# A change to a kernel

A Trainium2 kernel in raw Bass. Each change is traced through the code before it is run; then its result is given, and at the end why.

## The inputs

From the reference program:

~~~python
D_MODEL = 1024
BATCH = 1
SEQ = 1024
DEPTH = 1
DEC_BATCH = 8
DEC_SEQ = 4
PAST_LEN = 8192
PAGE_SIZE = 128
SSM_D_INNER = 1536
SSM_HEAD_DIM = 64
SSM_HEADS = SSM_D_INNER // SSM_HEAD_DIM
SSM_GROUPS = 4
SSM_HEADS_PER_GROUP = SSM_HEADS // SSM_GROUPS
SSM_STATE = 128
SSM_CONV = 4
SSM_CHUNK = 128
SSM_CONV_DIM = SSM_D_INNER + 2 * SSM_GROUPS * SSM_STATE
GM_WIDTH = 512
GM_GROUPS = 4
GM_GROUP_DIM = GM_WIDTH // GM_GROUPS
GM_CHUNK = 128
IN_DIM = SSM_D_INNER + SSM_CONV_DIM + SSM_HEADS + 2 * GM_WIDTH
MEM_LEN = 256
MEM_HEADS = 4
MEM_HEAD_DIM = D_MODEL // MEM_HEADS
MOE_GROUPS = 4
MOE_EXPERTS_PER_GROUP = 4
MOE_EXPERTS = MOE_GROUPS * MOE_EXPERTS_PER_GROUP
MOE_TOP_K = 2
MOE_D_FF = 512
MOE_BLOCK = 128
NORM_EPS = 1e-6
kernel_name = 'hybrid_ssd_gmlp_hmoe_decode_step'
~~~

## The kernel

This version passes the check below. Parts that the changes do not touch are left out, as marked.

~~~python
from contextlib import ExitStack
import numpy as np
import concourse.bass as bass
import concourse.mybir as mybir
from concourse.alu_op_type import AluOpType as ALU
ACT = mybir.ActivationFunctionType
AX = mybir.AxisListType.X
F32 = mybir.dt.float32
I32 = mybir.dt.int32
U32 = mybir.dt.uint32
F32R = mybir.dt.float32r
P = 128
BANK = 512
D = 1024
SEQ = 1024
NB, LS = 8, 4
NS = NB * LS
T = SEQ + NS
NC = SEQ // P
NT = NC + 1
# ... lines 21 to 34 left out
NE = NG * EPG
FF = 512
FK = FF // P
EPS = 1e-6
# ... lines 39 to 47 left out
    def __init__(self, eng, sem, base=0):
        self.eng, self.sem, self.base, self.n = eng, sem, base, 0
# ... lines 50 to 60 left out
        self.ctx = ExitStack()
        self.names, self.sems, self.n_out = [], [], 0
    def sb(self, name, shape, dt=F32, ctx=None):
        if name in self.names:
            name = f"{name}_{len(self.names)}"
        self.names.append(name)
        return (ctx or self.ctx).enter_context(self.nc.sbuf_tensor(name, list(shape), dt))
# ... lines 68 to 70 left out
    def alias(self, name, shape, at):
        return self.nc.alloc_sbuf_tensor_at(name, list(shape), F32R, offset=at)
    def alias32(self, name, shape, at):
        return self.nc.alloc_sbuf_tensor_at(name, list(shape), F32, offset=at)
# ... lines 75 to 77 left out
    def sem(self, name):
        s = self.nc.alloc_semaphore(name)
        self.sems.append(s)
        return s
    def keep_busy(self, bank, n):
        for _ in range(n):
            self.nc.tensor.matmul(self.psum[:, bank, 0:P], self.ident[:], self.ident[:], start=True, stop=True)
# ... lines 85 to 97 left out
    ps = g.psum
# ... lines 99 to 128 left out
def stage_norm(g, tag, x, gain, dst, tiles, x_dram=None):
    nc, ps = g.nc, g.psum
# ... lines 131 to 135 left out
        ss = g.sb("n_ss", [P, tiles], ctx=ctx)
        ms = g.sb("n_ms", [P, tiles], ctx=ctx)
        rstd = g.sb("n_rstd", [P, tiles], ctx=ctx)
        s_x = g.sem(tag + "_x_loaded")
        s_zero = g.sem(tag + "_x_padded")
        s_sq = g.sem(tag + "_squares")
        s_ms = g.sem(tag + "_means")
# ... lines 143 to 198 left out
    nc.tensor.matmul(out, ah, w_h, start=start, stop=False)
    nc.tensor.matmul(out, ah, w_l, start=False, stop=False)
    return nc.tensor.matmul(out, al, w_h, start=False, stop=stop)
# ... lines 202 to 204 left out
        self.s_w = [g.sem(f"t_w_loaded{i}") for i in range(2)]
        self.w_in = g.d["w_in"][0].rearrange("(k p) n -> p k n", p=P)
    def load(self, sp, q, col):
        sp.dma_start(self.w[:, q], self.w_in[:, :, col]).then_inc(self.s_w[q], 16)
# ... lines 209 to 215 left out
        self.s_x = [g.sem(f"r_x_loaded{i}") for i in range(self.RING)]
# ... lines 217 to 230 left out
        for name, at in VEC.items():
# ... lines 232 to 237 left out
        for dst, name in ((g.dtb[:], "dt_bias"), (g.dskip[:], "d_skip"), (g.lng[:], "gm_ln_g"),
                          (g.lnb[:], "gm_ln_b"), (g.bs[:].rearrange("p g t -> p (g t)"), "gm_bs")):
# ... lines 240 to 242 left out
        src = d["x_prompt"][0][t * P:(t + 1) * P, :] if t < NC else d["x_sample"].rearrange("b t n -> (b t) n")
        sp.dma_start(self.x[0:src.shape[0], q, :], src).then_inc(self.s_x[q], 16)
    def load(self, sp):
        self.load_x(sp, 0)
        sp.dma_start(self.gain, self.g.flat["norm_mix"].partition_broadcast(P)).then_inc(self.s_gain, 16)
        for p in range(DK // 2):
            sp.dma_start(self.w[:, 0, 2 * p:2 * p + 2, :], self.w_in[:, 2 * p:2 * p + 2, COL_V:COL_V + BANK]
                         ).then_inc(self.s_w0[p], 16)
        for t in range(1, self.RING):
            self.load_x(sp, t)
def stage_rows(g, first):
    nc, ps = g.nc, g.psum
# ... lines 255 to 259 left out
    with ExitStack() as ctx:
        wh = g.sb("r_w_high", [P, DK, BANK], F32R, ctx=ctx)
        wl = g.sb("r_w_low", [P, DK, BANK], F32R, ctx=ctx)
# ... lines 263 to 266 left out
        junk = zs[:, 0:2, :].rearrange("p b n -> p (b n)")
# ... lines 268 to 275 left out
        ah, al = g.acs_parts
        s_at, s_ahr, s_alr, s_ast = (g.sem("r_acs_" + n) for n in ("turned", "high", "low", "stored"))
        s_sq, s_ms, s_xr, s_xn, s_tr, s_xz = (g.sem("r_x_" + n) for n in (
            "squared", "mean", "rstd", "normed", "turned", "padded"))
        s_w = [g.sem(f"r_w_loaded{i}") for i in range(2)]
# ... lines 281 to 295 left out
        s_hh, s_hl = g.sem("r_act_high"), g.sem("r_act_low")
        s_wh, s_wl, s_wf = g.sem("r_w_high_ready"), g.sem("r_w_low_ready"), g.sem("r_w_parts_used")
        s_dh, s_dl = g.sem("r_wdt_high_ready"), g.sem("r_wdt_low_ready")
        s_vt, s_stt, s_ve, s_aexp = g.sem("r_vec_turned"), g.sem("r_state_turned"), g.sem("r_vec_read"), g.sem("r_alog_exp")
        s_hr, s_vs = g.sem("r_sample_raw"), g.sem("r_sample_v_stored")
        PW, VB = 4, 5
# ... lines 302 to 475 left out
            def square(t):
                act.wait_ge(first.s_x[t % RING], 16 * (t // RING + 1))
                if t:
                    act.wait_ge(s_sq, t)
                nc.scalar.activation(junk, x[:, t % RING, :], ACT.Square, accum_out=xs[:, t:t + 1]).then_inc(s_sq, 1)
# ... lines 481 to 546 left out
            def normed(t):
                dve.wait_ge(s_xr, t + 1)
                nc.vector.scalar_tensor_tensor(x[:, t % RING, :], x[:, t % RING, :], xs[:, t:t + 1], gr,
                                               ALU.mult, ALU.mult).then_inc(s_xn, 1)
# ... lines 551 to 654 left out
    nc, ps = g.nc, g.psum
# ... lines 656 to 658 left out
        w, s_w = first.w, first.s_w
        wh = g.sb("t_w_high", [P, 2, DK, P], F32R, ctx=ctx)
        wl = g.sb("t_w_low", [P, 2, DK, P], F32R, ctx=ctx)
# ... lines 662 to 670 left out
        s_wh, s_wl = g.sem("t_w_high_ready"), g.sem("t_w_low_ready")
# ... lines 672 to 898 left out
def stage_ssd(g):
    nc, ps = g.nc, g.psum
    hh, hl = g.hT_high, g.hT_low
    w_gate = g.d["w_gate"][0].rearrange("(k p) n -> p k n", p=P)
    XW = R * HD
# ... lines 904 to 922 left out
        y = g.sb("s_y", [P, 2, XW], ctx=ctx)
# ... lines 924 to 926 left out
        junk = g.sb("s_junk", [P, XW], ctx=ctx)
        h = g.sb("s_h", [P, G, XW], ctx=ctx)
        ss = g.sb("s_ss", [P, G], ctx=ctx)
        rs = g.sb("s_rs", [P, G], ctx=ctx)
        wh = g.sb("s_w_high", [P, 2, DK, P], F32R, ctx=ctx)
        wl = g.sb("s_w_low", [P, 2, DK, P], F32R, ctx=ctx)
# ... lines 933 to 935 left out
        s_dl = [g.sem(f"s_sums_loaded{i}") for i in range(2)]
# ... lines 937 to 939 left out
        s_xr, s_e, s_ss, s_yn, s_ye = (g.sem("s_" + x) for x in (
            "x_rows", "exp", "squares", "y_normed", "yT_written"))
        s_mn, s_cbm, s_att, s_y1, s_y2, s_h = (g.sem("s_" + x) for x in (
            "differences_clamped", "cb_masked", "att", "y1", "y2", "h_updated"))
        s_xdd, s_hd, s_y3, s_yz, s_ms, s_rs = (g.sem("s_" + x) for x in (
            "xdd", "h_decayed", "y3", "yz", "mean", "rstd"))
        s_ht, s_ho = g.sem("s_h_turned"), g.sem("s_h_rows_ready")
        s_w = [g.sem(f"s_w_loaded{i}") for i in range(2)]
        s_wh, s_wl = g.sem("s_w_high_ready"), g.sem("s_w_low_ready")
# ... lines 949 to 970 left out
            def load(c, gg):
                x = g.x_scr[c].rearrange("p f t -> p f t")
                sp.dma_start(xin[:, gg, 0:3, :], x[:, 3 * gg:3 * gg + 3, :]).then_inc(s_in[gg], 16)
                sp.dma_start(xin[:, gg, 3:5, :], x[:, XF + gg:CF:G, :]).then_inc(s_in[gg], 16)
# ... lines 975 to 1264 left out
def stage_ssd_sample(g, merge):
    nc, ps, c = g.nc, g.psum, NC
    XW = R * HD
    gain = VEC["ssm_norm"]
    RING, OUTS, PT = 5, 3, 3
    h_in = g.d["state_ssm"][0].rearrange("b (h e) p n -> h (e p) b n", e=P // HD)
    h_out = g.out["ssm_s"].rearrange("b (f p) n -> f p b n", p=P)
    XR, BR, XG, CB, AC, TA, YO, YD = 0, 3, 4, 5, 6, 7, 4, 7
# ... lines 1273 to 1296 left out
        junk = g.sb("q_junk", [P, XW], ctx=ctx)
        ss = g.sb("q_ss", [P, 1], ctx=ctx)
# ... lines 1299 to 1312 left out
        s_y, s_sq, s_ms, s_rs, s_yn, s_yt = (g.sem("q_" + x) for x in (
            "y_chain", "squares", "mean", "rstd", "y_normed", "y_turned"))
# ... lines 1315 to 1317 left out
            def load(u):
                sp.dma_start(h0[:, u % RING], h_in[u]).then_inc(s_h0[u % RING], 16)
# ... lines 1320 to 1522 left out
class MergeIn:
    KT = XF + GMF
    KS = (slice(XF, KT), slice(0, XF))
    def __init__(self, g, at):
        self.g, self.at = g, at
        self.w = g.alias32("m_w", [P, self.KT, P], at)
        self.s_w = [g.sem(f"m_w_loaded{i}") for i in range(2)]
        self.s_yb = [g.sem(f"q_prompt_y_loaded{i}") for i in range(3)]
        self.s_ho = [g.sem(f"q_h_stored{i}") for i in range(3)]
        self.src = [g.d[n][0].rearrange("(k p) n -> p k n", p=P) for n in ("w_b_proj", "w_a_proj")]
    def load(self, sp, f, q):
        sp.dma_start(self.w[:, self.KS[q]], self.src[q][:, :, bass.ds(f * P, P)]).then_inc(self.s_w[q], 16)
def stage_merge(g, first, query_w):
    nc, ps, d = g.nc, g.psum, g.d
    yh, yl = g.y_parts
    uh, ul = g.u_parts
    KT, KS = first.KT, first.KS
# ... lines 1540 to 1542 left out
        wh = g.sb("m_w_high", [P, KT, P], F32R, ctx=ctx)
        wl = g.sb("m_w_low", [P, KT, P], F32R, ctx=ctx)
        gt = g.sb("m_gates", [P, 2, T], ctx=ctx)
        mo = g.sb("m_out", [P, 2, T], ctx=ctx)
        s_w, s_yb, s_ho = first.s_w, first.s_yb, first.s_ho
# ... lines 1548 to 1550 left out
        s_wh, s_wl = g.sem("m_w_high_ready"), g.sem("m_w_low_ready")
# ... lines 1552 to 1671 left out
def stage_out_query(g, x, x_dram, w, qT, qT_at, kv_at, mem):
    nc, ps, d = g.nc, g.psum, g.d
    wv = d["w_out"][0].rearrange("(k p) n -> p k n", p=P)
    wq = d["w_mem_q"][0].rearrange("(k p) n -> p k n", p=P)
    PW, AP_, MB, TB = 4, 3, 4, 6
    TPP = NT // AP_
    QC = P // NS
    with ExitStack() as ctx:
        wh = g.alias("v_w_high", [P, DK, BANK], qT_at + DK * BANK * 4)
        wl = g.alias("v_w_low", [P, DK, BANK], kv_at)
        act_T, al = g.R1T, g.R1_low
        ah = g.sb("v_act_high", [P, DK, T], F32R, ctx=ctx)
        xn = g.sb("v_xn", [P, 2, D], ctx=ctx)
        gr = g.sb("v_gain", [P, D], ctx=ctx)
        ss = g.sb("v_squares", [P, NT], ctx=ctx)
# ... lines 1687 to 1690 left out
        s_w = [[g.sem(f"v_w_loaded{j}_{p}") for p in range(PW)] for j in range(2)]
        s_x, s_gr = g.sem("v_x_loaded"), g.sem("v_gain_loaded")
# ... lines 1693 to 1695 left out
        s_z, s_az, s_mm, s_ad, s_ah, s_al, s_wh, s_wl, s_wf = (g.sem("v_" + n) for n in (
            "x_padded", "act_padded", "product", "added", "act_high", "act_low", "w_high", "w_low", "w_parts_used"))
        s_sq, s_ms, s_rs, s_xn, s_tr, s_hh, s_hl = (g.sem("v_" + n) for n in (
            "squared", "mean", "rstd", "normed", "turned", "h_high", "h_low"))
# ... lines 1700 to 1841 left out
            def square(c):
                act.wait_ge(s_ad, order(1, c) + 1)
                if c >= 2:
                    act.wait_ge(s_tr, c - 1)
                nc.scalar.activation(xn[:, c % 2, :], x[:, c, :], ACT.Square, accum_out=ss[:, c:c + 1]).then_inc(s_sq, 1)
            def h_high(c):
                act.wait_ge(s_tr, c + 1)
                nc.scalar.activation(ah[:, :, cols(c)], turned(c), ACT.Copy).then_inc(s_hh, 1)
# ... lines 1850 to 1904 left out
            def normed(c):
                dve.wait_ge(s_rs, c + 1)
                nc.vector.scalar_tensor_tensor(xn[:, c % 2, :], x[:, c, :], ss[:, c:c + 1], gr[:],
                                               ALU.mult, ALU.mult).then_inc(s_xn, 1)
# ... lines 1909 to 1954 left out
        self.rows = g.alias32("km_rows", [P, MT, D], rows_at)
# ... lines 1956 to 1958 left out
        self.s_gr, self.s_w = g.sem("k_gain_loaded"), g.sem("k_first_w_loaded")
        self.s_sq, self.s_ms, self.s_rs, self.s_xn = (g.sem("k_" + x) for x in ("squared", "mean", "rstd", "normed"))
    def load(self, sp):
        d = self.g.d
        for t in range(MT):
            sp.dma_start(self.rows[:, t, :], d["mem_prompt"][0][t * P:(t + 1) * P, :]).then_inc(self.s_mem[t], 16)
        sp.dma_start(self.gain, self.g.flat["norm_memkv"].partition_broadcast(P)).then_inc(self.s_gr, 16)
        wk = d["w_mem_k"][0].rearrange("(k p) n -> p k n", p=P)
        for p in range(self.EARLY):
            sp.dma_start(self.w[:, p], wk[:, 2 * p:2 * p + 2, 0:BANK]).then_inc(self.s_w, 16)
def stage_memory(g, kT, vr, first):
    nc, ps, d = g.nc, g.psum, g.d
    wkv = [d[n][0].rearrange("(k p) n -> p k n", p=P) for n in ("w_mem_k", "w_mem_v")]
    KT, PB, RING, PW = 0, 4, 4, 4
# ... lines 1973 to 2019 left out
            def product(n):
                j, t = n // MT, n % MT
                pe.wait_ge(s_ml, min(n + 1, MT))
                if n >= 4:
                    pe.wait_ge(s_ev, n - 3)
                for k in range(DK):
                    if t == 0 and k % 2 == 0:
                        pe.wait_ge(s_wl, PW * j + k // 2 + 1)
                    mm = matmul3(nc, ps[:, PB + n % 4, :], mh[:, k, t * P:(t + 1) * P], ml_[:, k, t * P:(t + 1) * P],
                                 wh[:, j % 2, k, :], wl[:, j % 2, k, :], k == 0, k == DK - 1)
                mm.then_inc(s_mm, 1)
# ... lines 2031 to 2094 left out
def stage_attention(g, qT, kT, vr, oT, mem_o):
# ... lines 2096 to 2100 left out
    with ExitStack() as ctx:
# ... lines 2102 to 2125 left out
            def load(ring, src, n, sem):
                sp.dma_start(ring[:, n % 2], src[n].rearrange("(t p) n -> p t n", p=P)).then_inc(sem[n % 2], 16)
# ... lines 2128 to 2235 left out
        def _(act):
            def exp(m):
                for i in range(2):
# ... lines 2239 to 2241 left out
                    nc.scalar.activation(pr[:, m % 2, i, :], ps[:, S + m % 2, i * ML:(i + 1) * ML], ACT.Exp,
                                         bias=nb[:, m % 2, i:i + 1], scale=SCALE,
                                         accum_out=sm[:, m % 2, i:i + 1]).then_inc(s_e, 1)
# ... lines 2245 to 2254 left out
            def sample_exp(n):
                act.wait_ge(t_nb, n + 1)
                nc.scalar.activation(prs[:], ps[:, SS, 0:ML], ACT.Exp, bias=st[:, 1:2], scale=SCALE,
                                     accum_out=st[:, 2:3]).then_inc(t_e, 1)
# ... lines 2259 to 2270 left out
        def _(dve):
# ... lines 2272 to 2277 left out
            def normed(m):
                q = m % 2
                dve.wait_ge(s_e, 2 * m + 2)
                nc.vector.reciprocal(ri[:, q, :], sm[:, q, :]).then_inc(s_ri, 1)
                dve.wait_ge(s_ri, m + 1)
                nc.vector.tensor_tensor(pr[:, q], pr[:, q], last(ri[:, q, :], ML), ALU.mult).then_inc(s_pn, 1)
# ... lines 2284 to 2332 left out
def stage_o_router(g, act_T, w, x, m):
    nc, ps, d = g.nc, g.psum, g.d
    NR = NG + NE
    PW, MB, TQ, LG, PR, CN, TB = 4, 4, 4, 6, 7, 0, 1
# ... lines 2337 to 2341 left out
    with ExitStack() as ctx:
        wh = g.sb("o_w_high", [P, DK, BANK], F32R, ctx=ctx)
        wl = g.sb("o_w_low", [P, DK, BANK], F32R, ctx=ctx)
        ah = g.sb("o_act_high", [P, DK, TP], F32R, ctx=ctx)
        al = g.R1_low
# ... lines 2347 to 2349 left out
        ss = g.sb("o_ss", [P, NT], ctx=ctx)
# ... lines 2351 to 2375 left out
        dst = g.sb("o_dest", [P, 2, NT], ctx=ctx)
# ... lines 2377 to 2392 left out
        s_gr, s_w, s_xst = g.sem("o_gain_loaded"), g.sem("o_w_loaded"), [g.sem(f"o_xg_stored{i}") for i in range(2)]
        s_res = [g.sem(f"o_residual_stored{i}") for i in range(NT)]
        s_mm, s_ad, s_ah, s_al, s_wh, s_wl, s_wf = (g.sem("o_" + n) for n in (
            "product", "added", "act_high", "act_low", "w_high", "w_low", "w_parts_used"))
        s_sq, s_ms, s_rstd, s_xg = g.sem("o_squares"), g.sem("o_means"), g.sem("o_rstd_ready"), g.sem("o_xg_ready")
        s_tr, s_ha, s_hd, s_lt = g.sem("o_turned"), g.sem("o_hT_even"), g.sem("o_hT_odd"), g.sem("o_tile_logits")
        s_c, s_c2, s_v, s_x, s_p, s_pr, s_tb, s_oh = (g.sem("o_" + n) for n in (
# ... lines 2400 to 2456 left out
        def _(pe):
# ... lines 2458 to 2465 left out
            def product(j, c):
# ... lines 2467 to 2540 left out
        def _(act):
# ... lines 2542 to 2549 left out
            def square(t):
                act.wait_ge(s_ad, NT + t + 1)
                if t >= 2:
                    act.wait_ge(s_tr, t - 1)
                    act.wait_ge(s_xst[t % 2], 16 * (t // 2))
                nc.scalar.activation(xg[:, t % 2, :], x[:, t, :], ACT.Square, accum_out=ss[:, t:t + 1]).then_inc(s_sq, 1)
# ... lines 2556 to 2578 left out
        def _(dve):
# ... lines 2580 to 2598 left out
            def normed(t):
                dve.wait_ge(s_rstd, t + 1)
                nc.vector.scalar_tensor_tensor(xg[:, t % 2, :], x[:, t, :], ss[:, t:t + 1], gr[:],
                                               ALU.mult, ALU.mult).then_inc(s_xg, 1)
# ... lines 2603 to 2728 left out
PC = DK * FF // 2
PIECES = 6
GU = 4
DW = PIECES - GU
def place_pieces(g):
# ... lines 2734 to 2736 left out
    g.pieces = g.big[:, 0:PIECES * PC].rearrange("p (q n) -> p q n", n=PC)
    g.s_piece = [g.sem(f"e_piece_loaded{i}") for i in range(PIECES)]
    def load_piece(sp, e, p):
        half, kt = p % 2, (DK, DK, FK)[p // 2] // 2
        src = weights[p // 2][e][:, half * kt:(half + 1) * kt, :]
        sp.dma_start(g.pieces[:, p, :].rearrange("p (k n) -> p k n", k=kt), src).then_inc(g.s_piece[p], 16)
    g.load_piece = load_piece
# ... lines 2744 to 2750 stand in the diff
        wl = g.sb("e_w_low", [P, PIECES, PC], F32R, ctx=ctx)
        tab = m.tab
        idx = g.sb("e_idx", [P, 1], U32, ctx=ctx)
        rows = g.sb("e_rows", [P, 1], U32, ctx=ctx)
        xb = g.sb("e_x", [P, D], ctx=ctx)
        xh = g.sb("e_xT_high", [P, DK, P], F32R, ctx=ctx)
        xl = g.sb("e_xT_low", [P, DK, P], F32R, ctx=ctx)
        sg = g.sb("e_silu", [P, FF], ctx=ctx)
        hh = g.sb("e_h", [P, FF], ctx=ctx)
        hth = g.sb("e_hT_high", [P, FK, P], F32R, ctx=ctx)
        htl = g.sb("e_hT_low", [P, FK, P], F32R, ctx=ctx)
        ob = g.sb("e_out", [P, D], ctx=ctx)
# ... lines 2763 to 2783 stand in the diff
        s_x = g.sem("e_x_gathered")
        s_wh, s_wl, s_dh, s_dl, s_xt, s_xh, s_xl, s_g, s_u, s_sg, s_h, s_ht, s_hh, s_hl, s_dn, s_oc, s_o, s_of = (
            g.sem("e_" + x) for x in (
                "w_high", "w_low", "down_high", "down_low", "x_turned", "x_high", "x_low", "gate", "up", "silu",
                "h", "h_turned", "h_high", "h_low", "down", "out_copied", "out_stored", "out_free"))
        block = ctx.enter_context(nc.Block("experts"))
        def rows_of(c):
            return P if c < NC else NS
        def start(eng, e):
            return eng.value_load(m.start[0:1, bass.ds(e, 1)], min_val=0, max_val=NBLK)
        def more(eng, e):
            return eng.value_load(m.more[0:1, bass.ds(e, 1)], min_val=0, max_val=NBLK)
# ... lines 2796 to 2813 stand in the diff
                for p in pieces:
                    if p < GU:
                        sp.wait_ge(s_wl, (e - 1) * GU + p + 1)
                    else:
                        sp.wait_ge(s_dl, (e - 1) * DW + p - GU + 1)
                    g.load_piece(sp, e, p)
            load(1, range(GU))
# ... lines 2821 to 2837 stand in the diff
                pool.wait_ge(s_xt, b + 1)
                pool.sem_inc(s_go, 1)
                nc.gpsimd.tensor_copy(idx[:], tab[:, bass.ds(b, 1)]).then_inc(s_ix, 1)
                pool.wait_ge(s_ix, b + 1)
                pool.sem_inc(s_go, 1)
                nc.gpsimd.indirect_dma_start(
                    out=xb[:], out_offset=None, in_=g.h_scr,
                    in_offset=bass.IndirectOffsetOnAxis(ap=idx[:, 0:1], axis=0)).then_inc(s_x, 16)
            def finish(b):
# ... lines 2847 to 2851 left out
                nc.gpsimd.indirect_dma_start(
                    out=g.res_scr, out_offset=bass.IndirectOffsetOnAxis(ap=rows[:, 0:1], axis=0),
                    in_=ob[:], in_offset=None, compute_op=ALU.add).then_inc(s_o, 16)
                pool.wait_ge(s_o, b * 16 + 16)
                pool.sem_inc(s_of, 1)
            for b in range(3):
# ... lines 2858 to 2915 stand in the diff
            pe.sem_inc(s_xt, 1)
            def turn(b):
                pe.wait_ge(s_x, b * 16 + 16)
                pe.wait_ge(s_xl, b)
                for k in range(DK):
# ... lines 2921 to 2933 stand in the diff
                return mm
            def hidden(e, b):
                pe.wait_ge(s_xl, b + 1)
                pe.wait_ge(s_sg, b)
                product(GA, xh, xl, 0, DK, FF, 0, lambda i: pe.wait_ge(s_wl, e * GU + 1 + i)).then_inc(s_g, 1)
                pe.wait_ge(s_h, b)
                product(UP, xh, xl, 2, DK, FF, 0, lambda i: pe.wait_ge(s_wl, e * GU + 3 + i)).then_inc(s_u, 1)
                turn(b + 1)
            def down(e, b):
                pe.wait_ge(s_hl, b + 1)
                pe.wait_ge(s_oc, b)
# ... lines 2945 to 2979 stand in the diff
                return nc.scalar.activation(dst, src, ACT.Copy)
            def turned(b):
                act.wait_ge(s_xt, b + 2)
                act.wait_ge(s_u, b)
                copy_(xh[:].rearrange("p k t -> p (k t)"), flat(ps[:, X:X + 2, :])).then_inc(s_xh, 1)
# ... lines 2985 to 2990 left out
            def silu(b):
                act.wait_ge(s_g, b + 1)
                act.wait_ge(s_h, b)
                nc.scalar.activation(sg[:], ps[:, GA, :], ACT.Silu).then_inc(s_sg, 1)
            def h_high(b):
                act.wait_ge(s_ht, b + 1)
                act.wait_ge(s_dn, b)
                copy_(hth[:].rearrange("p k t -> p (k t)"), ps[:, HT, :]).then_inc(s_hh, 1)
            def down_parts(e):
# ... lines 3000 to 3029 stand in the diff
                if not final:
                    high(e + 1, 0)
                    high(e + 1, 1)
                turned(b + 1)
# ... lines 3034 to 3048 stand in the diff
            high(0, 1)
# ... lines 3050 to 3056 stand in the diff
                dve.wait_ge(s_xh, b + 1)
                nc.vector.tensor_tensor(xl[:].rearrange("p k t -> p (k t)"), flat(ps[:, X:X + 2, :]),
                                        xh[:].bitcast(F32).rearrange("p k t -> p (k t)"), ALU.subtract).then_inc(s_xl, 1)
            def low(e, p):
                dve.wait_ge(s_wh, e * GU + p + 1)
                nc.vector.tensor_tensor(wl[:, p, :], raw[:, p, :], wh[:, p, :].bitcast(F32),
# ... lines 3063 to 3068 left out
            def h_low(b):
                dve.wait_ge(s_hh, b + 1)
                nc.vector.tensor_tensor(htl[:].rearrange("p k t -> p (k t)"), ps[:, HT, :],
                                        hth[:].bitcast(F32).rearrange("p k t -> p (k t)"), ALU.subtract).then_inc(s_hl, 1)
            def down_parts(e):
                for p in range(GU, PIECES):
# ... lines 3075 to 3086 stand in the diff
                    low(e + 1, 1)
                gated(b)
                turned(b + 1)
# ... lines 3090 to 3124 stand in the diff
        self.row = g.sb("row", [P, NBLK + 1], ctx=ctx)
        self.tw = g.sb("tw", [P, NBLK + 2], ctx=ctx)
        self.start = g.sb("start", [P, NE], I32, ctx=ctx)
        self.more = g.sb("more", [P, NE], I32, ctx=ctx)
def build(nc, d, out, stages=99):
    g = Prog(nc, d, out, stages)
    flat = {}
# ... lines 3132 to 3144 left out
    g.res_scr = nc.dram_tensor("res_scr", [T + P, D], F32, kind="Internal").ap()
# ... lines 3146 to 3275 left out
~~~

## The check

Each version is built for the chip and then run in the instruction-level simulator with its race detector on. The run must end, and the outputs must be finite and agree with the reference within bounds. A version can fail by a data race, a semaphore race, a deadlock, NaN or inf, wrong values, a read of memory that it has not written, or a refusal by the build. The simulator fills memory that was never written with NaN and refuses most reads of bytes that still belong to an earlier tile.

## Change 1, to the kernel above

~~~diff
--- before.py
+++ after.py
@@ -2744,7 +2744,7 @@
 FAR = 65536.0
 def stage_experts(g, m):
     nc, ps, d = g.nc, g.psum, g.d
-    X, GA, UP, HT, DN = 0, 2, 3, 4, 5
+    X, GA, UP, HT, DN, SPREAD = 0, 2, 3, 4, 5, 7
     with ExitStack() as ctx:
         raw, s_w = g.pieces, g.s_piece
         wh = g.sb("e_w_high", [P, PIECES, PC], F32R, ctx=ctx)
@@ -2763,21 +2763,35 @@
         far = g.sb("e_sample_rows", [P, NBLK + 1], ctx=ctx)
         row_s = g.sb("e_sample_row", [P, NBLK + 1], U32, ctx=ctx)
         free = [g.big[:, i * D:(i + 1) * D] for i in range(2 * NT)]
-        held = GU * PC // D
+        held = DW * PC // D
         kept = PIECES * PC // D
-        x = free[kept:] + free[0:NT - (2 * NT - kept)]
-        gf, rr, r1, ly = free[held - 4:held]
-        junk = g.sb("e_y_squares", [P, 2, D], ctx=ctx)
-        ss = g.sb("e_squares", [P, NT + 2], ctx=ctx)
-        rows0, idx_s, idx_s1 = (g.sb("e_" + n, [P, 1], U32, ctx=ctx) for n in ("rows_last", "idx_sample", "idx_sample_before"))
+        raw_l = g.big[:, 0:DW * PC].rearrange("p (q n) -> p q n", n=PC)
+        wl_l = g.alias("e_last_down_low", [P, DW, PC], g.big_at)
+        wh_l = g.alias("e_last_down_high", [P, DW, PC], g.big_at + kept * D * 4)
+        x = free[kept + held:] + free[held:kept]
+        x, gf = x[0:NT], x[NT]
+        order = [NC] + list(range(NC))
+        groups = (order[0:2], order[2:5], order[5:8], order[8:9])
+        rr, r1 = (g.sb("e_" + n, [P, D], ctx=ctx) for n in ("last_rows", "before_rows"))
+        ss = g.sb("e_squares", [P, NT + 3], ctx=ctx)
+        rows0, rows1, idx_s, idx_s1 = (g.sb("e_" + n, [P, 1], U32, ctx=ctx) for n in (
+            "rows_last", "rows_before", "idx_sample", "idx_sample_before"))
+        to_p, to_s = (g.sb("e_" + n, [P, 1], U32, ctx=ctx) for n in ("before_to_prompt", "before_to_sample"))
+        row_l, row_b, far_b, tw_l, both = (g.sb("e_" + n, [P, 1], ctx=ctx) for n in (
+            "row_last", "row_before", "sample_row_before", "weight_last", "in_both"))
+        diag = g.sb("e_rows_diagonal", [P, P], ctx=ctx)
+        same = g.sb("e_same_row", [P, P], ctx=ctx)
         s_far, s_main, s_gf, s_rr = (g.sem("e_" + n) for n in ("sample_rows", "others_added", "gain_loaded", "last_rows_gathered"))
         s_l = [g.sem(f"e_x_loaded{i}") for i in range(NT)]
-        s_fo = g.sem("e_y_stored")
+        s_fs, s_fo = g.sem("e_y_sample_stored"), g.sem("e_y_stored")
         s_ss, s_ms, s_rs, s_y = (g.sem("e_y_" + n) for n in ("squares", "mean", "rstd", "ready"))
-        s_last, s_la, s_lx = (g.sem("e_last_" + n) for n in ("out", "added", "indices"))
-        s_r1 = g.sem("e_before_rows_gathered")
-        s_lss, s_lms, s_lrs, s_ly, s_lo = ([g.sem(f"e_{w}_{n}") for w in ("before", "last")] for n in (
-            "squares", "mean", "rstd", "ready", "stored"))
+        s_lx, s_dg, s_rt, s_sm, s_to = (g.sem("e_" + n) for n in (
+            "last_indices", "rows_diagonal", "rows_spread", "same_rows", "before_targets"))
+        s_d0, s_ob0, s_ov, s_rp, s_fin, s_fss = (g.sem("e_last_" + n) for n in (
+            "down_half", "before_half", "overlap", "rows_ready", "sum", "sum_squares"))
+        s_r1, s_r1a, s_bss = g.sem("e_before_rows_gathered"), g.sem("e_before_added"), g.sem("e_before_squares")
+        s_lms, s_lrs, s_ly, s_lo = ([g.sem(f"e_{w}_{n}") for w in ("before", "last")] for n in (
+            "mean", "rstd", "ready", "stored"))
         s_ix = g.sem("e_idx_ready")
         s_rw = g.sem("e_rows_ready")
         s_go = g.sem("e_waited")
@@ -2796,18 +2810,23 @@
         def within(b):
             return nc.s_assert_within(b, 0, NBLK - 2, skip_runtime_bounds_check_because=(
                 "an expert's blocks are at most its slots over 128 and one more, NBLK - 1 in all"))
-        def each_block(eng, plain, last_of):
+        def each_block(eng, plain, last_of, at_last):
             def expert(e, final):
                 first, n = start(eng, e), more(eng, e)
                 with eng.If(n > 0):
                     with eng.Fori(0, n) as i:
-                        plain(e, i, within(first + i))
+                        plain(e, i, within(first + i), final)
                 last_of(e, n, within(first + n), final)
             with eng.Fori(0, NE - 1) as e:
                 expert(e, False)
+            at_last()
             expert(NE - 1, True)
         def flat(ap):
             return ap.rearrange("p b t -> p (b t)")
+        def spans(i):
+            cols = [c for c in groups[i] if c < NC]
+            return [(cols[0], cols[-1] + 1, P)] + [(NC, NT, NS)] * (NC in groups[i])
+        rstds = [sum(len(spans(q)) for q in range(i + 1)) for i, q in enumerate(groups) for _ in q]
         @block.sync
         def _(sp):
             def load(e, pieces):
@@ -2821,17 +2840,23 @@
             with sp.Fori(0, NE - 2) as e:
                 load(e + 2, range(GU))
                 load(e + 1, range(GU, PIECES))
-            load(NE - 1, range(GU, PIECES))
+            down_w = d["w_expert_down"][0].rearrange("e (k p) n -> e p k n", p=P)[NE - 1]
+            for i in range(DW):
+                sp.wait_ge(s_wl, (NE - 1) * GU + i + 1)
+                sp.dma_start(raw_l[:, i, :].rearrange("p (k n) -> p k n", n=D),
+                             down_w[:, i * (FK // 2):(i + 1) * (FK // 2), :]).then_inc(s_w[GU + i], 16)
             sp.wait_ge(s_wl, NE * GU)
+            sp.wait_ge(s_dl, (NE - 1) * DW)
             sp.dma_start(gf, g.flat["norm_final"].partition_broadcast(P)).then_inc(s_gf, 16)
             sp.wait_ge(s_main, 1)
-            for c in range(NT):
+            for c in order:
                 sp.dma_start(x[c][0:rows_of(c)], g.res_scr[c * P:c * P + rows_of(c), :]).then_inc(s_l[c], 16)
-            for c in range(NT):
-                sp.wait_ge(s_y, c + 1)
+            for i, c in enumerate(order):
+                sp.wait_ge(s_y, i + 1)
                 dst = g.out["y_p"][c * P:(c + 1) * P, :] if c < NC else g.out["y_s"]
-                sp.dma_start(dst, x[c][0:rows_of(c)]).then_inc(s_fo, 16)
-            sp.wait_ge(s_fo, 16 * NT)
+                sp.dma_start(dst, x[c][0:rows_of(c)]).then_inc(s_fo if c < NC else s_fs, 16)
+            sp.wait_ge(s_fs, 16)
+            sp.wait_ge(s_fo, 16 * NC)
         @block.gpsimd
         def _(pool):
             def gather(b):
@@ -2858,58 +2883,70 @@
                 gather(b)
             nb = within(start(pool, NE - 1) + more(pool, NE - 1))
             before = within(nb - 1)
+            pool.wait_ge(s_far, 3)
+            for dst, src, b in ((row_l, m.row, nb), (row_b, m.row, before), (far_b, far, before), (tw_l, m.tw, within(nb + 1)),
+                                (rows0, tab, nb), (rows1, tab, before), (idx_s, row_s, nb)):
+                nc.gpsimd.tensor_copy(dst[:], src[:, bass.ds(b, 1)]).then_inc(s_lx, 1)
+            pool.wait_ge(s_lx, 7)
+            nc.gpsimd.tensor_scalar(diag[:], g.ident[:], row_l[:, 0:1], None, ALU.mult).then_inc(s_dg, 1)
             with pool.Fori(0, before) as b:
                 gather(b + 3)
                 finish(b)
             pool.sem_inc(s_main, 1)
-            gather(nb + 2)
+            nc.gpsimd.indirect_dma_start(
+                out=rr[:], out_offset=None, in_=g.res_scr,
+                in_offset=bass.IndirectOffsetOnAxis(ap=rows0[:, 0:1], axis=0)).then_inc(s_rr, 16)
+            nc.gpsimd.indirect_dma_start(
+                out=r1[:], out_offset=None, in_=g.res_scr,
+                in_offset=bass.IndirectOffsetOnAxis(ap=rows1[:, 0:1], axis=0)).then_inc(s_r1, 16)
+            def factors(i):
+                for c, (lo, hi, n) in enumerate(spans(i)):
+                    s = ss[0:n, lo:hi]
+                    pool.wait_ge(s_ss, sum(len(q) for q in groups[0:i + 1]))
+                    nc.gpsimd.tensor_scalar(s, s, 1.0 / D, EPS, ALU.mult, ALU.add).then_inc(s_ms, 1)
+                for c, (lo, hi, n) in enumerate(spans(i)):
+                    s = ss[0:n, lo:hi]
+                    pool.wait_ge(s_ms, sum(len(spans(q)) for q in range(i + 1)))
+                    nc.gpsimd.tensor_tensor(s, s, g.mhalf[0:n, 0:hi - lo], ALU.pow).then_inc(s_rs, 1)
+            def factor(i):
+                s = ss[:, NT + i:NT + i + 1]
+                nc.gpsimd.tensor_scalar(s, s, 1.0 / D, EPS, ALU.mult, ALU.add).then_inc(s_lms[i], 1)
+                pool.wait_ge(s_lms[i], 1 + i)
+                nc.gpsimd.tensor_tensor(s, s, g.mhalf[:, 0:1], ALU.pow).then_inc(s_lrs[i], 1)
+            def to_prompt(i, row, src):
+                nc.gpsimd.indirect_dma_start(
+                    out=g.out["y_p"], out_offset=bass.IndirectOffsetOnAxis(ap=row[:, 0:1], axis=0),
+                    in_=src[:], in_offset=None, bounds_check=SEQ - 1, oob_is_err=False).then_inc(s_lo[i], 16)
+            def to_sample(i, row, src):
+                nc.gpsimd.indirect_dma_start(
+                    out=g.out["y_s"], out_offset=bass.IndirectOffsetOnAxis(ap=row[:, 0:1], axis=0),
+                    in_=src[:], in_offset=None, bounds_check=NS - 1, oob_is_err=False).then_inc(s_lo[i], 16)
+            factors(0)
+            pool.wait_ge(s_r1, 16)
             pool.wait_ge(s_oc, nb)
             pool.sem_inc(s_go, 1)
-            nc.gpsimd.tensor_copy(rows[:], tab[:, bass.ds(before, 1)]).then_inc(s_lx, 1)
-            nc.gpsimd.tensor_copy(rows0[:], tab[:, bass.ds(nb, 1)]).then_inc(s_lx, 1)
-            pool.wait_ge(s_far, 3)
-            nc.gpsimd.tensor_copy(idx_s1[:], row_s[:, bass.ds(before, 1)]).then_inc(s_lx, 1)
-            nc.gpsimd.tensor_copy(idx_s[:], row_s[:, bass.ds(nb, 1)]).then_inc(s_lx, 1)
-            pool.wait_ge(s_lx, 4)
-            for c in range(NT):
-                pool.wait_ge(s_l[c], 16)
-            nc.gpsimd.indirect_dma_start(
-                out=g.res_scr, out_offset=bass.IndirectOffsetOnAxis(ap=rows[:, 0:1], axis=0),
-                in_=ob[:], in_offset=None, compute_op=ALU.add).then_inc(s_o, 16)
-            def scaled(c, n, squares, mean, rstd, at):
-                pool.wait_ge(squares, at + 1)
-                nc.gpsimd.tensor_scalar(ss[0:n, c:c + 1], ss[0:n, c:c + 1], 1.0 / D, EPS, ALU.mult, ALU.add).then_inc(mean, 1)
-                pool.wait_ge(mean, at + 1)
-                nc.gpsimd.tensor_tensor(ss[0:n, c:c + 1], ss[0:n, c:c + 1], g.mhalf[0:n, 0:1], ALU.pow).then_inc(rstd, 1)
-            def written(i, row, row_in_sample, src):
-                pool.wait_ge(s_ly[i], 1)
-                nc.gpsimd.indirect_dma_start(
-                    out=g.out["y_p"], out_offset=bass.IndirectOffsetOnAxis(ap=row[:, 0:1], axis=0),
-                    in_=src, in_offset=None, bounds_check=SEQ - 1, oob_is_err=False).then_inc(s_lo[i], 16)
-                nc.gpsimd.indirect_dma_start(
-                    out=g.out["y_s"], out_offset=bass.IndirectOffsetOnAxis(ap=row_in_sample[:, 0:1], axis=0),
-                    in_=src, in_offset=None, bounds_check=NS - 1, oob_is_err=False).then_inc(s_lo[i], 16)
-                pool.wait_ge(s_lo[i], 32)
-            pool.wait_ge(s_ss, NT)
-            nc.gpsimd.tensor_scalar(ss[:, 0:NC], ss[:, 0:NC], 1.0 / D, EPS, ALU.mult, ALU.add).then_inc(s_ms, 1)
-            nc.gpsimd.tensor_scalar(ss[0:NS, NC:NT], ss[0:NS, NC:NT], 1.0 / D, EPS, ALU.mult, ALU.add).then_inc(s_ms, 1)
-            pool.wait_ge(s_ms, 2)
-            nc.gpsimd.tensor_tensor(ss[:, 0:NC], ss[:, 0:NC], g.mhalf[:, 0:NC], ALU.pow).then_inc(s_rs, 1)
-            nc.gpsimd.tensor_tensor(ss[0:NS, NC:NT], ss[0:NS, NC:NT], g.mhalf[0:NS, 0:1], ALU.pow).then_inc(s_rs, 1)
-            pool.wait_ge(s_o, nb * 16)
-            pool.sem_inc(s_of, 1)
-            nc.gpsimd.indirect_dma_start(
-                out=r1, out_offset=None, in_=g.res_scr,
-                in_offset=bass.IndirectOffsetOnAxis(ap=rows[:, 0:1], axis=0)).then_inc(s_r1, 16)
-            nc.gpsimd.indirect_dma_start(
-                out=rr, out_offset=None, in_=g.res_scr,
-                in_offset=bass.IndirectOffsetOnAxis(ap=rows0[:, 0:1], axis=0)).then_inc(s_rr, 16)
-            for i in range(2):
-                scaled(NT + i, P, s_lss[i], s_lms[i], s_lrs[i], 0)
-            pool.wait_ge(s_fo, 16 * NT)
-            written(0, rows, idx_s1, r1)
-            written(1, rows0, idx_s, ly)
-            pool.wait_ge(s_x, nb * 16 + 48)
+            nc.gpsimd.tensor_tensor(r1[:], r1[:], ob[:], ALU.add).then_inc(s_r1a, 1)
+            factors(1)
+            pool.wait_ge(s_bss, 1)
+            factor(0)
+            factors(2)
+            factors(3)
+            pool.wait_ge(s_fss, 2)
+            nc.gpsimd.tensor_tensor(ss[:, NT + 1:NT + 2], ss[:, NT + 1:NT + 2], ss[:, NT + 2:NT + 3], ALU.add).then_inc(s_lms[1], 1)
+            pool.wait_ge(s_lms[1], 1)
+            factor(1)
+            pool.wait_ge(s_to, 2)
+            pool.wait_ge(s_fs, 16)
+            pool.wait_ge(s_ly[0], 1)
+            to_sample(0, to_s, r1)
+            pool.wait_ge(s_ly[1], 1)
+            to_sample(1, idx_s, rr)
+            pool.wait_ge(s_fo, 16 * NC)
+            to_prompt(0, to_p, r1)
+            to_prompt(1, rows0, rr)
+            pool.wait_ge(s_lo[0], 32)
+            pool.wait_ge(s_lo[1], 32)
+            pool.wait_ge(s_x, nb * 16 + 32)
             pool.sem_inc(s_go, 1)
         @block.tensor
         def _(pe):
@@ -2921,13 +2958,13 @@
                     tr = nc.tensor.transpose(ps[:, X + k // 4, (k % 4) * P:(k % 4 + 1) * P],
                                              xb[:, k * P:(k + 1) * P], g.ident[:])
                 tr.then_inc(s_xt, 1)
-            def product(bank, ah, al, p, kt, n, col, split):
+            def product(bank, ah, al, p, kt, n, col, split, w=(wh, wl)):
                 for k in range(kt):
                     half = k // (kt // 2)
                     if k % (kt // 2) == 0:
                         split(half)
                     q, at = p + half, (k % (kt // 2)) * n + col
-                    w_h, w_l = wh[:, q, at:at + BANK], wl[:, q, at:at + BANK]
+                    w_h, w_l = (t[:, q, at:at + BANK] for t in w)
                     nc.tensor.matmul(ps[:, bank, :], ah[:, k, :], w_h, start=(k == 0), stop=False)
                     nc.tensor.matmul(ps[:, bank, :], ah[:, k, :], w_l, start=False, stop=False)
                     mm = nc.tensor.matmul(ps[:, bank, :], al[:, k, :], w_h, start=False, stop=(k == kt - 1))
@@ -2945,35 +2982,67 @@
                 for j in range(2):
                     mm = product(DN + j, hth, htl, 4, FK, D, j * BANK,
                                  lambda i: pe.wait_ge(s_dl, e * DW + 1 + i))
+                    if j == 0:
+                        mm.then_inc(s_d0, 1)
                 mm.then_inc(s_dn, 1)
+            def last_down_half(j):
+                mm = product(DN + j, hth, htl, 0, FK, D, j * BANK,
+                             lambda i: pe.wait_ge(s_dl, (NE - 1) * DW + 1 + i), (wh_l, wl_l))
+                mm.then_inc(s_d0 if j == 0 else s_dn, 1)
+            def last_down(b):
+                pe.wait_ge(s_hl, b + 1)
+                pe.wait_ge(s_oc, b)
+                for j in range(2):
+                    last_down_half(j)
+            def overlap(b, j):
+                if j == 0:
+                    pe.wait_ge(s_xl, b + 2)
+                    pe.wait_ge(s_ob0, 1)
+                else:
+                    pe.wait_ge(s_oc, b)
+                nc.tensor.matmul(ps[:, X + j, :], same[:], ob[:, j * BANK:(j + 1) * BANK], start=True, stop=True).then_inc(s_ov, 1)
             def turn_h(b):
                 pe.wait_ge(s_h, b + 1)
                 pe.wait_ge(s_hl, b)
                 for k in range(FK):
                     tr = nc.tensor.transpose(ps[:, HT, k * P:(k + 1) * P], hh[:, k * P:(k + 1) * P], g.ident[:])
                 tr.then_inc(s_ht, 1)
-            def others(e, first):
+            def others(e, first, down_of):
                 n = more(pe, e)
                 with pe.If(n > 0):
                     with pe.Fori(0, n) as i:
                         b = within(first + i)
                         hidden(e, b + 1)
-                        down(e, b)
+                        down_of(b)
                         turn_h(b + 1)
             g.keep_busy(UP, 23)
             turn(0)
             g.keep_busy(UP, 6)
             hidden(0, 0)
+            pe.wait_ge(s_dg, 1)
+            nc.tensor.matmul(ps[:, SPREAD, 0:P], g.ones[:], diag[:], start=True, stop=True).then_inc(s_rt, 1)
             turn_h(0)
-            others(0, 0)
-            with pe.Fori(0, NE - 1) as e:
+            others(0, 0, lambda b: down(0, b))
+            with pe.Fori(0, NE - 2) as e:
                 b = within(start(pe, e) + more(pe, e))
                 hidden(e + 1, b + 1)
                 down(e, b)
                 turn_h(b + 1)
-                others(e + 1, b + 1)
-            g.keep_busy(UP, 28)
-            down(NE - 1, within(start(pe, NE - 1) + more(pe, NE - 1)))
+                others(e + 1, b + 1, lambda b: down(e + 1, b))
+            b = within(start(pe, NE - 2) + more(pe, NE - 2))
+            hidden(NE - 1, b + 1)
+            down(NE - 2, b)
+            turn_h(b + 1)
+            others(NE - 1, b + 1, last_down)
+            nb = within(start(pe, NE - 1) + more(pe, NE - 1))
+            pe.wait_ge(s_sm, 1)
+            overlap(nb, 0)
+            g.keep_busy(SPREAD, 6)
+            pe.wait_ge(s_hl, nb + 1)
+            pe.wait_ge(s_oc, nb)
+            last_down_half(0)
+            overlap(nb, 1)
+            last_down_half(1)
         @block.scalar
         def _(act):
             def copy_(dst, src):
@@ -3000,30 +3069,46 @@
                 act.wait_ge(s_dn, start(act, e))
                 high_down(e, 4)
                 high_down(e, 5)
-            def out(n, done):
+            def out(n):
                 act.wait_ge(s_dn, n)
                 act.wait_ge(s_of, n)
                 nc.scalar.activation(ob[:], flat(ps[:, DN:DN + 2, :]), ACT.Copy,
+                                     scale=m.tw[:, bass.ds(n, 1)]).then_inc(s_oc, 1)
+            def out_half(n, j, halves, done):
+                act.wait_ge(halves, n)
+                act.wait_ge(s_of, n)
+                nc.scalar.activation(ob[:, j * BANK:(j + 1) * BANK], ps[:, DN + j, :], ACT.Copy,
                                      scale=m.tw[:, bass.ds(n, 1)]).then_inc(done, 1)
-            def square(c):
+            junk = (flat(ps[:, GA:GA + 2, :]), xb[:])
+            def square(i, b):
+                c = order[i]
                 n = rows_of(c)
                 act.wait_ge(s_l[c], 16)
-                if c >= 2:
-                    act.wait_ge(s_ss, c - 1)
-                nc.scalar.activation(junk[0:n, c % 2, :], x[c][0:n], ACT.Square, accum_out=ss[0:n, c:c + 1]).then_inc(s_ss, 1)
+                if i == 0:
+                    act.wait_ge(s_h, b + 1)
+                if i >= 2:
+                    act.wait_ge(s_ss, i - 1)
+                nc.scalar.activation(junk[i % 2][0:n], x[c][0:n], ACT.Square, accum_out=ss[0:n, c:c + 1]).then_inc(s_ss, 1)
             def last_squares():
-                act.wait_ge(s_r1, 16)
+                act.wait_ge(s_r1a, 1)
                 act.wait_ge(s_ss, NT)
-                nc.scalar.activation(junk[:, 0, :], r1, ACT.Square, accum_out=ss[:, NT:NT + 1]).then_inc(s_lss[0], 1)
-                act.wait_ge(s_la, 1)
-                nc.scalar.activation(junk[:, 1, :], ob[:], ACT.Square, accum_out=ss[:, NT + 1:NT + 2]).then_inc(s_lss[1], 1)
-            def plain(e, i, b):
+                nc.scalar.activation(junk[1], r1[:], ACT.Square, accum_out=ss[:, NT:NT + 1]).then_inc(s_bss, 1)
+                for j in range(2):
+                    act.wait_ge(s_fin, j + 1)
+                    nc.scalar.activation(junk[0][:, j * BANK:(j + 1) * BANK], rr[:, j * BANK:(j + 1) * BANK], ACT.Square,
+                                         accum_out=ss[:, NT + 1 + j:NT + 2 + j]).then_inc(s_fss, 1)
+            def last_high():
+                for i in range(DW):
+                    act.wait_ge(s_w[GU + i], NE * 16)
+                    copy_(wh_l[:, i, :], raw_l[:, i, :]).then_inc(s_dh, 1)
+            def plain(e, i, b, final):
                 silu(b)
                 turned(b + 1)
                 with act.If(b > 0):
-                    out(b, s_oc)
-                with act.If(i < 1):
-                    down_parts(e)
+                    out(b)
+                if not final:
+                    with act.If(i < 1):
+                        down_parts(e)
                 h_high(b)
             def last_of(e, n, b, final):
                 silu(b)
@@ -3034,15 +3119,20 @@
                 if not final:
                     high(e + 1, 2)
                     high(e + 1, 3)
-                with act.If(b > 0):
-                    out(b, s_oc)
-                with act.If(n < 1):
-                    down_parts(e)
-                h_high(b)
-                if final:
-                    for c in range(NT):
-                        square(c)
-                    out(b + 1, s_last)
+                if not final:
+                    with act.If(b > 0):
+                        out(b)
+                    with act.If(n < 1):
+                        down_parts(e)
+                    h_high(b)
+                else:
+                    for i in range(2):
+                        square(i, b)
+                    out_half(b, 0, s_d0, s_ob0)
+                    out_half(b, 1, s_dn, s_oc)
+                    h_high(b)
+                    for i in range(2, NT):
+                        square(i, b)
                     last_squares()
             act.sem_inc(s_of, 1)
             high(0, 0)
@@ -3050,7 +3140,7 @@
             turned(0)
             high(0, 2)
             high(0, 3)
-            each_block(act, plain, last_of)
+            each_block(act, plain, last_of, last_high)
         @block.vector
         def _(dve):
             def turned(b):
@@ -3075,12 +3165,18 @@
                     dve.wait_ge(s_dh, e * DW + p - GU + 1)
                     nc.vector.tensor_tensor(wl[:, p, :], raw[:, p, :], wh[:, p, :].bitcast(F32),
                                             ALU.subtract).then_inc(s_dl, 1)
-            def plain(e, i, b):
+            def plain(e, i, b, final):
                 gated(b)
                 turned(b + 1)
-                with dve.If(i < 1):
-                    down_parts(e)
+                if not final:
+                    with dve.If(i < 1):
+                        down_parts(e)
                 h_low(b)
+            def last_low():
+                for i in range(DW):
+                    dve.wait_ge(s_dh, (NE - 1) * DW + i + 1)
+                    nc.vector.tensor_tensor(wl_l[:, i, :], raw_l[:, i, :], wh_l[:, i, :].bitcast(F32),
+                                            ALU.subtract).then_inc(s_dl, 1)
             def last_of(e, n, b, final):
                 if not final:
                     low(e + 1, 0)
@@ -3090,35 +3186,68 @@
                 if not final:
                     low(e + 1, 2)
                     low(e + 1, 3)
-                with dve.If(n < 1):
-                    down_parts(e)
+                if not final:
+                    with dve.If(n < 1):
+                        down_parts(e)
                 h_low(b)
+            def same_rows():
+                dve.wait_ge(s_rt, 1)
+                nc.vector.tensor_scalar(same[:], ps[:, SPREAD, 0:P], row_b[:, 0:1], None, ALU.is_equal).then_inc(s_sm, 1)
+                dve.wait_ge(s_sm, 1)
+                nc.vector.tensor_reduce(both[:], same[:], AX, ALU.add).then_inc(s_sm, 1)
+                dve.wait_ge(s_sm, 2)
+                nc.vector.scalar_tensor_tensor(to_p[:], both[:], FAR, row_b[:], ALU.mult, ALU.add).then_inc(s_to, 1)
+                nc.vector.scalar_tensor_tensor(to_s[:], both[:], FAR, far_b[:], ALU.mult, ALU.add).then_inc(s_to, 1)
+            def at_last():
+                last_low()
+                same_rows()
             nc.vector.tensor_scalar(far[:], m.row[:], float(SEQ), FAR, ALU.is_lt, ALU.mult).then_inc(s_far, 1)
             dve.wait_ge(s_far, 1)
-            nc.vector.tensor_tensor(far[:], far[:], m.row[:], ALU.add).then_inc(s_far, 1)
+            nc.vector.scalar_tensor_tensor(far[:], m.row[:], -float(SEQ), far[:], ALU.add, ALU.add).then_inc(s_far, 1)
             dve.wait_ge(s_far, 2)
-            nc.vector.tensor_scalar(row_s[:], far[:], -float(SEQ), None, ALU.add).then_inc(s_far, 1)
+            nc.vector.tensor_copy(row_s[:], far[:]).then_inc(s_far, 1)
             low(0, 0)
             low(0, 1)
             turned(0)
             low(0, 2)
             low(0, 3)
-            each_block(dve, plain, last_of)
-            def normed(c):
+            each_block(dve, plain, last_of, at_last)
+            def normed(i):
+                c = order[i]
                 n = rows_of(c)
-                dve.wait_ge(s_rs, 1 if c < NC else 2)
+                dve.wait_ge(s_rs, rstds[i])
                 nc.vector.scalar_tensor_tensor(x[c][0:n], x[c][0:n], ss[0:n, c:c + 1], gf[0:n],
                                                ALU.mult, ALU.mult).then_inc(s_y, 1)
+            def rows_ready(j):
+                h = slice(j * BANK, (j + 1) * BANK)
+                if j == 0:
+                    dve.wait_ge(s_rr, 16)
+                dve.wait_ge(s_ov, j + 1)
+                nc.vector.tensor_tensor(rr[:, h], rr[:, h], ps[:, X + j, :], ALU.add).then_inc(s_rp, 1)
+            def summed(j, n):
+                h = slice(j * BANK, (j + 1) * BANK)
+                if j == 0:
+                    dve.wait_ge(s_d0, n)
+                else:
+                    dve.wait_ge(s_dn, n)
+                dve.wait_ge(s_rp, j + 1)
+                nc.vector.scalar_tensor_tensor(rr[:, h], ps[:, DN + j, :], tw_l[:, 0:1], rr[:, h],
+                                               ALU.mult, ALU.add).then_inc(s_fin, 1)
+            blocks = start(dve, NE - 1) + more(dve, NE - 1) + 1
             dve.wait_ge(s_gf, 16)
-            for c in range(NT):
-                normed(c)
-            dve.wait_ge(s_last, 1)
-            dve.wait_ge(s_rr, 16)
-            nc.vector.tensor_tensor(ob[:], ob[:], rr, ALU.add).then_inc(s_la, 1)
-            dve.wait_ge(s_lrs[0], 1)
-            nc.vector.scalar_tensor_tensor(r1, r1, ss[:, NT:NT + 1], gf, ALU.mult, ALU.mult).then_inc(s_ly[0], 1)
-            dve.wait_ge(s_lrs[1], 1)
-            nc.vector.scalar_tensor_tensor(ly, ob[:], ss[:, NT + 1:NT + 2], gf, ALU.mult, ALU.mult).then_inc(s_ly[1], 1)
+            for i in range(2):
+                normed(i)
+            rows_ready(0)
+            normed(2)
+            rows_ready(1)
+            summed(0, blocks)
+            normed(3)
+            summed(1, blocks)
+            for i in range(4, NT):
+                normed(i)
+            for i, t in enumerate((r1, rr)):
+                dve.wait_ge(s_lrs[i], 1)
+                nc.vector.scalar_tensor_tensor(t[:], t[:], ss[:, NT + i:NT + i + 1], gf, ALU.mult, ALU.mult).then_inc(s_ly[i], 1)
 class Tables:
     def __init__(self, g, ctx):
         self.tab = g.sb("tab", [P, NBLK + 1], U32, ctx=ctx)
~~~

### Trace

1. Hunks in order.
- Constants: SPREAD names PSUM bank 7.
- Layout: raw_l, wl_l, wh_l, x and gf are placed in g.big. junk and ly go, rr and r1 become own tensors, and diag, same, small columns and new semaphores appear.
- Helpers: each_block gains at_last and now passes final to plain too; spans and rstds are new.
- SP: the last down weights go to raw_l, x loads follow order, and s_fs is split from s_fo.
- Pool: early copies, diag, gathers rr and r1, no last accumulate, new factors and scatters.
- PE: s_d0, last_down, overlap, the SPREAD matmul.
- ACT: out_half, PSUM and xb as junk, last_high.
- DVE: last_low, same_rows, rows_ready, summed.

2. Layout. PC = 8*512/2 = 2048, so g.big has 18 slots of 1024 floats, with pieces in slots 0-11. held = 4 and kept = 12. raw_l and wl_l are slots 0-3 and wh_l is 12-15. x is slots 16, 17, 4..10 and gf is slot 11. These are disjoint apart from the deliberate raw_l/wl_l pair. That subtract is elementwise in place, after `dve.wait_ge(s_dh, (NE - 1) * DW + i + 1)`. The alias ends at byte 65536 of 73728.

3. Does the raw_l load overwrite the last expert's gate weights? Piece i holds the same bytes as raw_l[:, i]. `sp.wait_ge(s_wl, (NE - 1) * GU + i + 1)` follows low(NE-1, i), which followed the high copy. The bytes are free. Slots 4-11 wait for `s_wl, NE * GU` and `s_dl, (NE - 1) * DW`, so pieces 2-5 are read out.

4. Is s_w[4] still counted safely? Loads for experts 0..14 give 15*16 and the new one gives 256, as last_high expects. The old load waited on s_dl of expert 14, hence after ACT's wait for 240. The new load waits only for s_wl >= 61.
With more(14) >= 1, plain runs down_parts(14) before last_of reaches low(15, 0), so the order holds.
With more(14) = 0, ACT runs high(15, 0..3) first and `with act.If(n < 1): down_parts(e)` afterwards. SP can then issue the new DMA while ACT's wait for 240 is pending. The Trainium skill says two DMAs in flight on one semaphore can fill each other's count. This is a real gap on that branch. About 132 slots per expert on average leaves the branch undecided. The inputs' expert counts are not printed.

5. Block counts. Gathers: 3 + before = nb + 2, so s_x ends at nb*16 + 32. turn(nb+1) waits for exactly that. gather(nb+1) needs s_xt nb+2, given by turn(nb).
finish covers 0..nb-2, making s_of = nb with its initial one, which out_half(nb) needs. s_d0 reaches nb before the last block and nb+1 after, matching blocks.

6. Startup: PE waits for s_dg after hidden(0, 0), whose turn(1) raises s_xt to 3. That releases gather(2), then Pool waits for s_far 3 (DVE's first instructions) and seven copies, and writes diag. No cycle appears. DVE's same_rows needs s_rt, issued long before.

7. Junk buffers. Square 0 writes banks 2 and 3 after `act.wait_ge(s_h, b + 1)`, so GA and UP have been read. Square 1 writes xb after turned(nb+1), whose wait is s_xt nb+3, so the transposes finished reading xb. keep_busy moved to bank 7, and PE had waited for s_sm, so DVE's read of bank 7 is over.

8. The overlap product. ones.T @ diag gives row_l[j] in column j, assuming g.ones is the full matrix; its definition is left out. same[p, j] compares it with row_b[p], and same.T @ ob moves each previous-block row to its place in the last block. Bank X is free after s_xl nb+2, ob half 0 after s_ob0, and half 1 after s_oc nb. rr holds residual plus blocks up to nb-2, then overlap, then the weighted last product. tw index nb+1 matches out(n) using n for block n-1.
The bound in within(nb + 1) is exceeded only if nb = NBLK-2, the worst-case packing.

9. Targets. A prompt row gives far = 65536 + row - 1024, out of bounds for y_s. A row in both blocks gets another 65536, so r1 skips it and rr writes it. Thus to_sample(0) and to_sample(1), likewise the to_prompt pair, hit disjoint rows though no wait separates them. Could a detector count the whole tensor as written? The printed lines do not settle that; by bytes there is no conflict. Both kinds follow s_fs or s_fo completion.

10. Final factors. Groups are [8,0], [1,2,3], [4,5,6], [7], with rstds 2,2,3,3,3,4,4,4,5. Pool's s_ms and s_rs totals agree. ACT writes different ss columns. s_lms[1] goes 1 (add) then 2, and factor(1) waits for 2.
Cycle check: DVE normed(2) needs factors(1), which needs s_oc nb and five squares. ACT runs h_high, then squares 2-4. h_low(nb) is already before normed on DVE, so PE's last halves proceed. summed(0) needs s_d0 nb+1 and s_rp 1, both supplied. last_squares needs s_r1a, issued before factors(1), and s_fin from DVE. No cycle.

11. Legality. DVE reads one PSUM operand per instruction; ACT writes fp32 to PSUM; Pool touches SBUF only. Last matmuls use banks 5 and 6 separately. rr and r1 replace junk at equal size; the additions are about 1.1 KiB, and the total cannot be formed.

12. Weighing. The strongest suspicion is s_w[4] and s_w[5], where the new increment is not ordered after expert 14's wait, but only if more(14) = 0. Next are the unseparated scatters, disjoint by FAR. Nothing fails on every schedule. The riskiest new access that closes is the raw_l overwrite, closed by the s_wl wait. The forecast is a narrow pass, with a semaphore race as the main alternative.

Verdict before the run: it passes the check (chance of passing: 56 in 100).

### Result

The version failed with a semaphore race.

~~~text
SemaphoreRace: Activation (I-13381) waits for semaphore $105 e_piece_loaded4 >= 240, which can be met by SP (I-12119) (incremented it to 240) and also by SP (I-12131) (incremented it to 256): on hardware the wait may pass after either.
~~~

## Trying a fix

Step 4 found it. $105 is s_w[4]: ACT's wait for 240 belongs to expert 14's high_down(e, 4), and SP's increments to 240 and 256 are the down loads of experts 14 and 15. The new load waits only for s_wl. Expert 14's s_dl must precede it, for both pieces.

~~~diff
--- before.py
+++ after.py
@@ -2844,4 +2844,5 @@
             for i in range(DW):
                 sp.wait_ge(s_wl, (NE - 1) * GU + i + 1)
+                sp.wait_ge(s_dl, (NE - 2) * DW + i + 1)
                 sp.dma_start(raw_l[:, i, :].rearrange("p (k n) -> p k n", n=D),
                              down_w[:, i * (FK // 2):(i + 1) * (FK // 2), :]).then_inc(s_w[GU + i], 16)
~~~

Expert 14's low subtract of piece GU + i follows s_dh, which ACT raises after its wait for 240. The increment to 256 is therefore ordered after that wait whether more(14) is zero or not. The s_dl counts are 29 and 30, reached without the new data, so no cycle appears. The race may have hidden another fault: the two scatters into each output have no wait between them. A pass is somewhat more likely than not. Chance of passing: 66 in 100.

The patched version passed the check.

The run confirms that the added `s_dl` waits end the reported race; a chip was not tried. This cures the fault by restoring the removed order. Where `more(14)` is 0, neither half of the last down load can now start before expert 14's low part of the same piece is made. The body of `high_down` is left out, but the message reports ACT's wait for 240, and the patched run bears out that the wait comes before the `s_dl` counts. "have no wait between them" is false for `y_s`: `pool.wait_ge(s_ly[1], 1)` stands there, though none for completion.

## Why change 1 failed

The rule for a `>=` wait on DMA increments such as these is that an increment which the wait did not count must be ordered after that wait, or after the increments that it counted. The message applies it to two DMA loads on one semaphore.

Before the change, the last load waited for `s_dl` at 29 and 30. Those counts need ACT's high copies of expert 14, made after its waits.

A chip could be harmed. The Trainium skill's DMA page says two DMAs in flight on one semaphore can fill each other's count, so stale down weights could be copied.

The trace in hindsight. Step 4 found the exact pair of events, then left it open: "leaves the branch undecided". Its own average of about 132 slots against 128 per block makes an expert without a further block quite ordinary, and the code provides for it with `act.If(n < 1)`, so the order had to hold there too.

Step 12 went wrong in weighing. It ranked the gap as a possibility because "Nothing fails on every schedule", yet a semaphore race is a missing order, not an unlucky timing. Setting the old guard on `s_dl` beside the new one on `s_wl`, along ACT's order in `last_of`, shows that the protecting edge was removed.

The counts in steps 4, 5 and 10 hold. Step 9's "no wait separates them" is false for the `y_s` pair, as the wait for `s_ly[1]` stands between them; no wait for the first scatter's completion does. The patched version leaves the scatters of step 9 as they were and passes, so the check accepts them.

To carry over. When a DMA that shares a counting semaphore gets a different guard, check on every branch, zero-trip ones included, that the new guard still follows the consumer's wait for the previous count, or the increments which that wait counts. If one branch that the run is likely to take has neither order, forecast the semaphore race.
